# A change to a kernel

A Trainium2 kernel in raw Bass. Each change is traced through the code before it is run; then its result is given, and at the end why.

## The inputs

From the reference program:

~~~python
D_MODEL = 2048
BATCH = 1
SEQ = 256
DEPTH = 1
MIX_WIDTH = D_MODEL
RWKV_WIDTH = MIX_WIDTH // 2
RWKV_HEAD = 64
RWKV_HEADS = RWKV_WIDTH // RWKV_HEAD
DECAY_LORA = 64
AAA_LORA = 64
GATE_LORA = 160
RWKV_LN_EPS = 64e-5
ATT_WIDTH = MIX_WIDTH - RWKV_WIDTH
ATT_HEAD = 128
ATT_HEADS = ATT_WIDTH // ATT_HEAD
ATT_KV_HEADS = 2
IDX_HEADS = 16
IDX_HEAD = 64
TOPK_MAX = 256
Q_BLOCK = 128
ROPE_THETA = 500000.0
N_MEM = 256
CROSS_HEADS = 4
CROSS_HEAD = 128
D_FF = 4 * D_MODEL
NORM_EPS = 1e-5
RWKV_SPLITS = (RWKV_WIDTH, RWKV_WIDTH, RWKV_WIDTH, DECAY_LORA, AAA_LORA, GATE_LORA)
ATT_SPLITS = (ATT_WIDTH, ATT_KV_HEADS * ATT_HEAD, ATT_KV_HEADS * ATT_HEAD,
              IDX_HEADS * IDX_HEAD, IDX_HEAD, IDX_HEADS)
RWKV_COLS = sum(RWKV_SPLITS)
ATT_COLS = sum(ATT_SPLITS)
IN_COLS = RWKV_COLS + ATT_COLS
GRID_W = 64
CTX_LEN = 256
N_MIXERS = 3
N_MOD = 6
EPS = 1e-6
NEG_INF = -1e30
D_FF_2 = 5632
FFN_CONV = 3
CHUNK = 128
A_WIDTH = 2 * D_MODEL
A_GROUPS = 16
NA_HEADS = 16
def setup_inputs(seed=0):
    out = dict(first_inputs(seed))
    for name, value in second_inputs(seed + 1).items():
        if name != "x":
            out[name + "_2"] = value
    return out
def setup_inputs(seed=0):
    import zlib
    import numpy as np
    out = dict(_drawn_inputs(seed))
    spreads = {}
    factors = {'a0': 3.11,
     'k_k': 3.615,
     'lnx_w': 5.928,
     'lnx_b': 6.297,
     'norm_cross': 8.0,
     'norm_mem': 8.0,
     'norm_mlp': 7.546,
     'ffn_conv_b_2': 5.219}
    for name, (base, spread) in spreads.items():
        noise = np.random.default_rng([zlib.crc32(name.encode()), seed]).standard_normal(out[name].shape)
        drawn = base * np.exp(spread * noise) if base else spread * noise
        out[name] = jnp.asarray(drawn.astype(out[name].dtype))
    for name, factor in factors.items():
        out[name] = (out[name] * factor).astype(out[name].dtype)
    return out
~~~

## The kernel

This version passes the check below. Parts that the changes do not touch are left out, as marked.

~~~python
from contextlib import ExitStack
import numpy as np
import concourse.bass as bass
from concourse import mybir
F32 = mybir.dt.float32
F32R = mybir.dt.float32r
I32 = mybir.dt.int32
U8 = mybir.dt.uint8
ALU = mybir.AluOpType
ACT = mybir.ActivationFunctionType
AX_X = mybir.AxisListType.X
P = 128
T = 256
D = 2048
DC = D // P
RW = 1024
RWT = RW // P
CH = 64
# ... lines 19 to 28 left out
IDX_SCALE = 16 ** -0.5 * 64 ** -0.5
# ... lines 30 to 34 left out
for _name, _w in [("spare", 24), ("norm_mix", DC), ("norm_cross", DC), ("norm_mem", DC), ("norm_mlp", DC), ("norm_final", DC),
                  ("norm_g0", DC), ("norm_g1", DC), ("final_g", DC), ("c", DC), ("ada_b", 96), ("g_v", AWC),
                  ("conv", FF2C * 8), ("mu", 27), ("w0", RWT), ("a0", RWT), ("k_k", RWT), ("k_a", RWT),
                  ("r_k", RWT), ("lnx_w", RWT), ("lnx_b", RWT), ("inv_freq", 2), ("i64", CH),
                  ("omu", 27)]:
# ... lines 40 to 47 stand in the diff
TW = T + 1
C_ID, C_ONES, C_BLK1, C_BLK64, C_ROPE, C_ROPEI, C_DUP, C_DUPR = range(8)
class Steps:
    def __init__(self, sems, names):
        self.sems, self.names, self.next = sems, names.split(), [0] * len(sems)
    def wait(self, eng, g, i, name):
        eng.wait_ge(self.sems[g], len(self.names) * i + self.names.index(name) + 1)
# ... lines 55 to 58 left out
def make_mixers(nc, at, sem, A, K, e):
    proj, par, col, one, ps, ident, act_in = (e[x] for x in "proj par col one ps ident act_in".split())
    apart, preload = e["apart"], e["preload"]
    O1, O2, O3 = e["O_HI"], e["O_ACT"] + 16 * K, e["O_KV"]
# ... lines 63 to 112 left out
    OW = e["O_ACT"] + 16 * K
# ... lines 114 to 116 left out
    kd = at("kd", [P, 2, T], OW + 8 * K)
# ... lines 118 to 122 left out
    bias = at("bias", [P, 384], e["O_HL"] + 8 * K)
    wi = at("wi", [P, 2, 16], e["O_HL"] + 9 * K + 512)
# ... lines 125 to 141 left out
    swapped, kd_in, rt_zero = [sem(f"swapped{g}") for g in range(4)], sem("kd_in"), sem("rt_zero")
    SWAPPED = {}
# ... lines 144 to 148 left out
    pre_d, pre_a, tab_p = sem("pre_d"), sem("pre_a"), sem("tab_p")
    scored = lambda *js: "".join(f"a{j}{hd}{b} " for j in js for hd in range(2) for b in range(2))
    ID = Steps([sem("index_d")], "r0u r0t r0q r1u r1t r1q ki1 ki2 ki3 wi z r2u r2t r2q " + scored(0) + "r3u r3t r3q " +
# ... lines 152 to 158 left out
    HD = Steps([sem("att_d")], "".join(softmax(k) for k in range(4)) + "rc0 rc1 rc2 rc3 " + "".join(
        (softmax(k + 4) if k < 4 else "") + (f"rc{k + 3} " if 1 <= k < 5 else "") + f"lo{k} " for k in range(8)))
# ... lines 161 to 165 left out
    def sync(sp):
        for g in lanes:
            sp.wait_ge(YD.sems[g], RWKV_ALL)
    def loads(act):
        act.dma_start(blk[:, :, :], A["const"][:, C_BLK1:C_BLK1 + 2, :]).then_inc(mk_in, 16)
        act.dma_start(mk[:, :, :], A["masks"]).then_inc(mk_in, 16)
    def late_loads(act):
        act.dma_start(lwa0[:, :, :, :], A["lora"][0:2].rearrange("n p b c -> p n b c")).then_inc(lw_in, 16)
# ... lines 174 to 181 stand in the diff
    by_head = lambda x: x.rearrange("p (b h f) -> p h b f", b=2, h=2)
    def swap_rows(eng, name, tile):
        g, half, starts = SWAPPED[name][0], 8 if name[0] == "r" else 16, (0, CH) if name[0] == "r" else (0,)
        for a in starts:
            for to, fr in ((a, a + half), (a + half, a)):
                eng.dma_start(rt[g % 2][to:to + half, :, :], proj[fr:fr + half, tile:tile + 2, 1:TW]).then_inc(swapped[g], 16)
    def early_swaps(sp, stream):
        stream(0, 16)
# ... lines 190 to 198 stand in the diff
        swap_rows(sp, "r1", T_QI + 2)
    def gpsimd(pool):
        k = [0]
        def link(ins):
# ... lines 203 to 205 left out
        two_pi = 2 * np.pi
        c1 = 6.28125
        c2 = float(np.float32(two_pi - c1))
        c3 = float(two_pi - c1 - np.float64(np.float32(two_pi - c1)))
        magic = 12582912.0
        for x in (rt[0], rt[1], kd):
# ... lines 212 to 218 left out
        evacuated = lambda n: pool.wait_ge(e["evac_done"], 8 + 4 * n)
        def swap_halves(name, tile, last):
            ID.wait(pool, 0, 0, last)
# ... lines 222 to 261 left out
    def bank(i, g, what):
        return ps[:, BANKS[i > 0][what](g), :]
# ... lines 264 to 414 left out
    def index_scalar(act, n):
# ... lines 416 to 429 left out
        if n == 70:
            ID.wait(act, 0, 0, "k0q")
            act.wait_ge(e["sh_done"], MIXED.index(T_K + 1) + 1)
# ... lines 433 to 452 left out
    def index_vector(dve, n):
        def d(name, ins, chain=False):
            ID.done(ins, 0, name)
            if chain:
                ID.wait(dve, 0, 0, name)
# ... lines 458 to 465 left out
        def add_scores(j):
            IA.wait(dve, 0, 0, f"rl{j}")
            for hd in range(2):
                for b in range(2):
                    s = slice(0, P) if b == 0 else slice(P, 384)
                    d(f"a{j}{hd}{b}", dve.scalar_tensor_tensor(sc[:, s], rel[j % 2][:, hd, s], wi[:, b, 2 * j + hd:2 * j + hd + 1],
                                                               sc[:, s], ALU.mult, ALU.add), b == 1)
        if n == 30:
            IA.wait(dve, 0, 0, "s3")
            rope("r0", T_QI, 2)
        if n == 31:
            rope("r1", T_QI + 2, 2)
        if n == 32:
            dve.wait_ge(kd_in, 96)
            d("ki1", dve.tensor_tensor(kd[:, 0, :], kd[:, 0, :], tab[:, 2, :], ALU.mult))
            d("ki2", dve.tensor_tensor(kd[:, 1, :], kd[:, 1, :], tab[:, 3, :], ALU.mult), True)
# ... lines 482 to 488 stand in the diff
                                        (48, "q1", T_Q + 2, 0), (54, "q2", T_Q + 4, 0), (56, "q3", T_Q + 6, 0)):
            if n == at_n:
                rope(name, tile, table)
        for at_n, js in ((39, (0,)), (41, (1, 2)), (47, (3,)), (49, (4, 5)), (55, (6,)), (57, (7,))):
# ... lines 493 to 495 left out
        if n == 62:
            rope("k0", T_KA, 0)
        if n >= 64:
            select(dve, n - 64)
        if n == 72:
            dve.wait_ge(mk_in, 32)
            dve.tensor_scalar(omka, col("k_a", 0, RWT), -1.0, 1.0, ALU.mult, ALU.add).then_inc(pre_d, 1)
# ... lines 503 to 513 left out
        if n == 88:
            dve.wait_ge(e["sh_done"], MIXED.index(T_R + 1) + 1)
            bonus_d(dve, 0)
        if n == 94:
            dve.wait_ge(e["sh_done"], MIXED.index(T_V + 1) + 1)
# ... lines 519 to 521 left out
    def select(dve, n):
        def jd(name, ins, chain=False):
# ... lines 524 to 537 left out
        if n == 18:
            JD.wait(dve, 0, 0, "r71")
            jd("eq", dve.tensor_scalar(bias[:, :], wk[:, :], -3e38, None, ALU.is_equal), True)
            jd("bi", dve.tensor_scalar(bias[:, :], bias[:, :], 1e30, -1e30, ALU.mult, ALU.add))
    def index_tensor(pe, g, s):
        def scores(j):
            o = score_bank(j)
            for b in range(2):
                for hd in range(2):
                    q = slice(CH * hd, CH * hd + CH)
                    ins = pe.matmul(ps[:, o + hd, b * P:b * P + P * (b + 1)], proj[q, T_QI + j, 1 + b * P:1 + (b + 1) * P],
                                    ki2[q, 0:P * (b + 1)], start=True, stop=True)
            IT.done(ins, 0, f"h{j}")
# ... lines 551 to 556 stand in the diff
        if (g, s) == (4, 0):
            ID.wait(pe, 0, 0, "wi")
        if (g, s) == (4, 3):
            evacuated(4)
# ... lines 561 to 586 left out
        if (g, s) == (7, 3):
            evacuated(7)
            for v in range(2):
                for b in range(2):
                    ins = pe.transpose(ps[:, 1, (2 * v + b) * P:(2 * v + b + 1) * P],
                                       proj[:, T_VA + v, 1 + b * P:1 + (b + 1) * P], ident[:, :])
            IT.done(ins, 0, "vt")
# ... lines 594 to 600 stand in the diff
            norm_k_t(pe, 0)
            lora_t(pe, 0)
            gate_t(pe, 0)
        if (g, s) == (10, 0):
# ... lines 605 to 618 left out
    def pd(dve, i, g, name, ins, chain=False):
# ... lines 620 to 654 left out
    def decayed_d(dve, i, which=lanes):
# ... lines 656 to 663 left out
    def grown_d(dve, i, which=lanes):
# ... lines 665 to 671 left out
    def vector(dve, split_first):
# ... lines 673 to 677 left out
        def cd(i, g, name, ins, chain=False):
# ... lines 679 to 725 left out
        def yd_(i, g, name, ins, chain=False):
# ... lines 727 to 729 left out
        def mean(i):
# ... lines 731 to 734 left out
            for g in lanes:
                YT.wait(dve, g, i, "mu")
# ... lines 737 to 757 left out
                yd_(i, g, "lo", dve.tensor_tensor(act_in[:, n, T:2 * T], yq[g][:, :], act_in[:, n, 0:T].bitcast(F32),
                                                  ALU.subtract))
        def hd_(name, ins, chain=False):
# ... lines 761 to 833 left out
    rows = lambda c: slice(CH * c, CH * c + CH)
# ... lines 835 to 878 left out
    def turn_t(pe, i, which=lanes):
# ... lines 880 to 894 left out
    def tensor(pe):
# ... lines 896 to 898 left out
        def chunk_products(i):
            for g in lanes:
# ... lines 901 to 904 left out
                if i == 0 and g:
                    pe.wait_ge(e["evac_done"], e["p_done"])
# ... lines 907 to 954 left out
        def applied(i):
# ... lines 956 to 983 left out
            for g in lanes:
                for step, c, hd in [(0, 1, 0), (0, 2, 0), (0, 1, 1), (0, 2, 1)] + [
                        (step, c, hd) for cs_ in ((0, 1), (2,)) for step in (1, 2) for hd in range(2) for c in cs_]:
                    o, b, f = rows(c % 2), c // 2, rows(hd)
                    bank, n_at = 4 * g + (0 if c == 1 else 3), (1, 1, 2)[c] * CH
# ... lines 989 to 1103 left out
        for k in range(8):
# ... lines 1105 to 1107 left out
            if k >= 2:
                HD.wait(pe, 0, 0, f"lo{k - 2}")
# ... lines 1110 to 1113 left out
    return dict(sync=sync, early_swaps=early_swaps, gpsimd=gpsimd, scalar=scalar, vector=vector, tensor=tensor, loads=loads,
                late_loads=late_loads, lora_act=lora_act, index_scalar=index_scalar,
                index_vector=index_vector, index_tensor=index_tensor, lo=HD.sems[0], lo_all=len(HD.names))
# ... lines 1117 to 1160 left out
def mu_of(j):
    return max((t, j - t + MU_OF[t]) for t in MU_OF if t <= j)[1]
def staged(t, *stages):
    for s, f in enumerate(stages):
        if t >= s and f:
            f(t - s)
    if t == 3:
        for q in range(1, len(stages)):
            for s in range(q, len(stages)):
                if stages[s]:
                    stages[s](3 - (s - q))
class Lin:
# ... lines 1173 to 1178 left out
    def group(self, i, g):
        return self.g0 + i * len(self.lens) + g
    def tile(self, i, g, t):
        return 4 * self.group(i, g) + t
    def bank(self, g, t):
        return 4 * ((self.g0 + g) % 2) + t
def build(nc, A, out):
# ... lines 1186 to 1194 left out
    def at(name, shape, off, dt=F32, end=None):
        size = 4
        for d in shape[1:]:
            size *= d
# ... lines 1199 to 1205 stand in the diff
    h = at("h", [P, DC, T], 0)
    raw = at("raw", [P, RING, SLOT], O_RAW)
    whi = at("whi", [P, RING, SLOT], O_HI, F32R)
    wlo = at("wlo", [P, RING, SLOT], O_LO, F32R)
    xn = at("xn", [P, DC, 2 * T], O_XN, F32R)
    act_in = at("act_in", [P, DC, 2 * T], O_ACT, F32R)
    proj = at("proj", [P, NT, TW], O_P)
    kv = at("kv", [P, 8, T], O_KV)
    adaw = at("adaw", [P, 2, SLOT], O_ADA)
    par = at("par", [P, NPAR], O_PAR)
    hl = at("hl", [P, 4, T], O_TMP)
    tt = at("tt", [P, 4, T], O_TMP + 4 * K)
# ... lines 1218 to 1222 left out
    zero = at("zero", [P, 1], O_TMP + 11 * K + 576)
# ... lines 1224 to 1251 left out
    ps = ctx.enter_context(nc.psum_tensor("ps", [P, 8, 512], F32))
    def col(name, j=0, n=1):
        c = COL[name] + j
        return par[:, bass.ds(c, n)] if not isinstance(c, int) else par[:, c:c + n]
# ... lines 1256 to 1258 left out
    for name, it, lens in [("w_in", 6, [8, 8]), ("mix_out", 1, [8] * 4), ("kv", 1, [8, 8]), ("q", 1, [8]),
                           ("o", 1, [2] * 4), ("mlp", 4, [8] * 8), ("a_v", 4, [8, 8]), ("a_uo", 2, [8] * 8),
                           ("ffn", 2, [8] * 12), ("ffn_tail", 1, [8] * 6 + [6] * 4)]:
# ... lines 1262 to 1276 left out
    hi_done, lo_done, slot_used, tile_done, hl_done, evac_done = sems(
# ... lines 1278 to 1320 left out
    mixer = make_mixers(nc, at, sem, A, K, dict(O_HI=O_HI, O_ACT=O_ACT, O_KV=O_KV, proj=proj, par=par,
                                                col=col, one=one, ps=ps, ident=ident, act_in=act_in,
                                                evac_done=evac_done, apart=apart, preload=preload, memx=memx, mem_in=mem_in, par_in=par_in,
                                                O_HL=O_TMP, O_RAW=O_RAW, O_ADA=O_ADA, xn_ready=xn_ready, sh_done=sh_done,
# ... lines 1325 to 1329 left out
    def tile_wait(eng, lin, i, g, t):
        if t < 3:
            eng.wait_ge(tile_done, 3 * lin.group(i, g) + t + 1)
        else:
            eng.wait_ge(slot_used, lin.slot(i, lin.ends[g]) + RING)
# ... lines 1335 to 1338 left out
    def cross_scalar(act, split):
        split(0, 0)
        preload(act, ACT.Exp)
        for k in range(6):
            if k < 4:
                XD.wait(act, 0, 0, f"ng{k}")
                for b in range(2):
                    XA.done(act.activation(sx[:, k, b, :], sx[:, k, b, :], ACT.Exp,
                                           bias=stx[:, k, b:b + 1], accum_out=stx[:, k, 2 + b:3 + b]), 0, f"e{k}{b}")
# ... lines 1348 to 1390 left out
    def cross_tensor(pe):
# ... lines 1392 to 1405 left out
        for k in range(4):
# ... lines 1407 to 1409 left out
            if k >= 2:
                XD.wait(pe, 0, 0, f"lo{k - 2}")
# ... lines 1412 to 1420 left out
    def rstd_scalar(act):
        preload(act, ACT.Sqrt)
        act.wait_ge(v_summed, 2)
        act.activation(avs[:, 2, :], avs[:, 1, :], ACT.Sqrt, scale=-2.0).then_inc(v_root, 1)
        act.wait_ge(v_summed, 6)
        act.wait_ge(mix_in, 32)
        for k in range(4):
            w = slice(4 * k, 4 * k + 4)
            act.activation(wsr[0][:, w, :], wst[:, w, :], ACT.Copy, scale=avs[:, 3, 0:1]).then_inc(w_scaled, 1)
# ... lines 1430 to 1457 left out
    def mixing(pe, g, s):
# ... lines 1459 to 1465 left out
        pe.wait_ge(evac_done, 8 + 4 * (uo.g0 + g))
# ... lines 1467 to 1474 left out
    def _(sp):
        for q in range(4):
            sp.dma_start(h[:, 4 * q:4 * q + 4, :], A["xT"][:, 4 * q:4 * q + 4, :]).then_inc(x_in[q], 16)
        def load(n, r):
            sp.wait_ge(lo_done, n + 1)
            sp.dma_start(raw[:, r, :], A["stream"][bass.ds(n, 1), :, :].rearrange("a p c -> (a p) c"))\
              .then_inc(w_landed[r], 16)
        def load_ada(m, r):
            sp.wait_ge(ada_sum, m + 1)
# ... lines 1484 to 1495 left out
        sp.wait_ge(mixer["lo"], mixer["lo_all"])
# ... lines 1497 to 1511 left out
        sp.wait_ge(mixed, 16)
        stream_with_ada(uo.n0 + 64, ADA_MLP + ADA_V, ADA_V)
        stream(L["ffn"].n0, NSLOT)
        for q in range(4):
            sp.wait_ge(fin_done, 4 * q + 4)
            sp.dma_start(out[:, 4 * q:4 * q + 4, :], fin[:, 4 * q:4 * q + 4, :]).then_inc(out_in, 16)
        sp.wait_ge(out_in, 64)
    @block.gpsimd
    def _(pool):
        pool.memset(proj[:, :, 0:1], 0.0).then_inc(cols_zero, 1)
        pool.memset(zero[:, :], 0.0).then_inc(cols_zero, 1)
        pool.memset(ones[:, :], 1.0).then_inc(cols_zero, 1)
        def sum_squares(nm):
# ... lines 1525 to 1527 left out
            if nm == "mem":
                pool.wait_ge(stat_done, 1)
                pool.sem_inc(ss_done, 1)
# ... lines 1531 to 1542 left out
        mixer["gpsimd"](pool)
        pool.memset(gq[:, 0, :], 1.0).then_inc(gq_done, 1)
        pool.tensor_tensor(gq[:, 1, :], col("norm_final", 0, DC), col("norm_final", 0, DC), ALU.mult).then_inc(gq_done, 1)
# ... lines 1546 to 1550 left out
    def _(act):
        act.dma_start(par[:, :], A["par"]).then_inc(par_in, 16)
        act.dma_start(ident[:, :], A["const"][:, C_ID, :]).then_inc(const_in, 16)
        mixer["loads"](act)
        loop = looped(act)
        def split(lin):
            def f(i, p):
                r = p % RING
                act.wait_ge(w_landed[r], 16 * (lin.n0 // 4 + i * (lin.S // 4) + p // 4 + 1))
# ... lines 1560 to 1569 stand in the diff
                    act.wait_ge(ss_done, n0 + j - 3)
                act.activation(dst[:, j % 4, :], src[:, j, :], ACT.Square).then_inc(sq_done, 1)
        def norm(nm):
            n = 2 if nm == "final" else 1
            y, x = (nx[:, 1, :], nx[:, 0, :]) if nm in ("mem", "cross") else (nt[:, 2:2 + n, :], nt[:, 0:n, :])
            act.wait_ge(rt_done, NORM[nm] + n)
            act.activation(y, x, ACT.Sqrt, scale=-2.0).then_inc(rs_done, n)
        def prepare(nm, shift=None, chunks=range(DC), ahead=None):
            dst, x = act_in if nm == "cross" else xn, sqm if nm == "mem" else tt
            for j in chunks:
                if ahead and j in range(3, 14, 2) and (nm == "mix" or j > 4):
                    ahead(0, (j + 1) // 2)
                act.wait_ge(xp_done, XP[nm] + j + 1)
                b = zero[:, :] if shift is None else mod[:, shift + j:shift + j + 1]
                act.activation(dst[:, j, 0:T], x[:, j % 4, :], ACT.Identity, bias=b).then_inc(xh_done, 1)
        def residual(nm, i, down):
            def f(g):
                def q(t):
# ... lines 1588 to 1591 left out
                    act.activation(tt[:, t, :], h[:, j, :], ACT.Square).then_inc(sq_done, 1)
                    if nm == "mlp" and j < 12:
                        if j >= 4:
                            act.wait_ge(ss_done, SQ_AT[nm] + 2 * (j - 4) + 2)
                        act.activation(tg[:, t, :], h[:, j, :], ACT.Square, scale=col("norm_final", j)).then_inc(sq_done, 1)
                return q
            return f
        def high_square(i, m):
            act.wait_ge(r_done, AI["mlp"] + 16 * i + m + 1)
            act.activation(act_in[:, m, 0:T], tt[:, m % 4, :], ACT.Square)
            act.activation(tt[:, m % 4, :], tt[:, m % 4, :], ACT.Square).then_inc(ah_done, 1)
        def high(nm, i, m):
            act.wait_ge(r_done, AI[nm] + 16 * i + m + 1)
            act.activation(act_in[:, m, 0:T], tt[:, m % 4, :], ACT.Copy).then_inc(ah_done, 1)
        def run(nm, evac, aside=None, early=None):
            lin = L[nm]
            schedule(unrolled if nm in ("w_in", "a_v", "a_uo") else loop, lin.iters, lin.lens, split(lin), lambda i, g, t: evac(lin, i, g, t),
                     primed(nm), split(L[AHEAD[nm]]) if nm in AHEAD and nm not in LATE else None, aside, nm in TAIL_FIRST, early,
# ... lines 1610 to 1612 left out
        for q in range(4):
            act.wait_ge(x_in[q], 16)
            squares(h, tt, 0, range(4 * q, 4 * q + 4))
        split(L["w_in"])(0, 0)
        norm("mix")
        split(L["w_in"])(0, 1)
        prepare("mix", ahead=split(L["w_in"]))
        act.wait_ge(par_in, 16)
        def w_in(lin, i, g, t):
            def before(t):
                j = 8 * i + 4 * g + t
                if j in MIXED:
                    c = MIXED.index(j)
# ... lines 1626 to 1634 stand in the diff
                mixer["lora_act"](act)
            if n == 60:
                mixer["late_loads"](act)
            mixer["index_scalar"](act, n)
        run("w_in", w_in, index)
        mixer["scalar"](act, split(L["mix_out"]))
        act.wait_ge(mixer["lo"], mixer["lo_all"])
        act.dma_start(one(cbc[:, :, :]), A["crow"].to_broadcast([P, D])).then_inc(c_in, 16)
# ... lines 1643 to 1650 left out
        run("mix_out", lambda lin, i, g, t: staged(t, lambda t: half(lin, i, g, t), residual("mix_out", i, 0)(g)),
# ... lines 1652 to 1657 left out
        def values(lin, b):
            if b > 1:
                return
            if b == 0:
                act.wait_ge(tile_done, 3 * lin.group(0, 1) + 3)
            else:
                act.wait_ge(slot_used, lin.slot(0, lin.ends[1]) + RING)
            act.activation(vx[:, :, b, :], ps[:, lin.bank(1, 2 * b), :].rearrange("p (a c) -> p a c", a=4), ACT.Copy)\
               .then_inc(evac_done, 2)
            act.sem_inc(hl_done, 2)
# ... lines 1668 to 1675 left out
        def gained(i, p):
# ... lines 1677 to 1681 left out
            for j in range(j0, j0 + 4):
                act.wait_ge(evac_done, L["o"].tile(0, j // 4, j % 4) + 9)
                act.activation(xn[:, j, 0:T], h[:, j, :], ACT.Identity, bias=zero[:, :], scale=col("norm_mlp", j)).then_inc(xh_done, 1)
            squares(h, tt, SQ["mlp"][0], range(j0, j0 + 4))
        run("o", lambda lin, i, g, t: None, gained)
        act.sem_inc(hl_done, 16)
# ... lines 1688 to 1703 left out
        def a_v(lin, i, g, b):
# ... lines 1705 to 1707 left out
            if b == 0:
                act.wait_ge(tile_done, 3 * lin.group(i, g) + 3)
# ... lines 1710 to 1712 left out
            act.activation(v, ps[:, lin.bank(g, 2 * b), :].rearrange("p (a c) -> p a c", a=2), ACT.Gelu_apprx_tanh)\
               .then_inc(evac_done, 2)
            act.wait_ge(evac_done, lin.tile(i, g, 2 * b + 1) + 9)
            act.activation(tt[:, 2 * b:2 * b + 2, :], v, ACT.Square, accum_out=ssq[:, b, o:o + 1]).then_inc(v_done, 1)
        run("a_v", a_v)
        act.sem_inc(hl_done, 32)
        rstd_scalar(act)
        def a_uo(lin, i, g, t):
            def gelu(t):
                act.wait_ge(evac_done, lin.tile(i, g, t) + 9)
                act.activation(tt[:, t, :], tt[:, t, :], ACT.Gelu_apprx_tanh).then_inc(g_done, 1)
# ... lines 1724 to 1730 left out
        def ffn(nm, up):
            def f(lin, i, g, t):
# ... lines 1733 to 1735 left out
                def middle(t):
                    act.wait_ge(evac_done, lin.tile(i, g, t) + 9)
# ... lines 1738 to 1756 left out
    def _(dve):
        dve.sem_inc(lo_done, RING)
        dve.sem_inc(evac_done, 8)
        dve.sem_inc(ada_sum, 4)
# ... lines 1761 to 1770 left out
        def sum_ada(n):
            q, half, r = n // 2, n % 2, n % 4
            dve.wait_ge(ada_landed[r], 16 * (n // 4) + 16)
            if half:
                dve.wait_ge(ada_sum, n + 4)
            dve.tensor_tensor_reduce(ada_land[r], ada_land[r], cbc[:, half, :], 1.0,
                                     mod[:, q:q + 1] if half else col("ada_b", q), ALU.mult, ALU.add, mod[:, q:q + 1])\
               .then_inc(ada_sum, 1)
        def sum_two_slots_on(n0):
            def f(i, p):
                if p % 2 and p < 67:
                    if p == 5:
# ... lines 1783 to 1791 stand in the diff
            b = stat_bank[nm]
            if nm in norm_after:
                dve.wait_ge(evac_done, 8 + 4 * norm_after[nm])
            wide = nm in ("mem", "cross")
# ... lines 1796 to 1802 left out
            ins = dve.tensor_scalar(half_x if n == 1 else nt[:, 0, :], x, -0.5 / D, -0.5 * eps, ALU.mult, ALU.add)
            if n == 1:
                ins.then_inc(rt_done, 1)
            else:
                ins.then_inc(rstd_done, 1)
                links[0] += 1
                link(dve.tensor_scalar(nt[:, 6, :], ps[:, b:b + 2, 1], -0.5 / D, None, ALU.mult))
# ... lines 1810 to 1818 left out
        def prepare(nm, src, gain, shift=None, chunks=range(DC), ahead=None):
            dst, x = act_in if nm == "cross" else xn, sqm if nm == "mem" else tt
# ... lines 1821 to 1825 left out
            for j in chunks:
                r = rstd[:, :] if nm in ("mem", "cross") else scale_of(nm)
                if j == 0 and nm in SPREADS:
                    dve.wait_ge(spread_done, SPREADS.index(nm) + 1)
# ... lines 1830 to 1842 left out
        def residual(nm, i, down, gate=None):
            def f(g):
                def q(t):
# ... lines 1846 to 1853 left out
                    dve.wait_ge(evac_done, L[nm].tile(i, g, t) + 9)
# ... lines 1855 to 1866 left out
        def run(nm, evac, aside=None, early=None):
            lin = L[nm]
            schedule(unrolled if nm in ("w_in", "mlp", "a_v", "a_uo") else loop, lin.iters, lin.lens, split(lin), lambda i, g, t: evac(lin, i, g, t),
                     primed(nm), split(L[AHEAD[nm]]) if nm in AHEAD and nm not in LATE else None, aside, nm in TAIL_FIRST, early,
# ... lines 1871 to 1874 left out
        norm("mix", EPS_1)
        split(L["w_in"])(0, 0)
        prepare("mix", h, lambda j: col("norm_mix", j), ahead=split(L["w_in"]))
        dve.wait_ge(cols_zero, 2)
        dve.tensor_scalar(col("omu", 0, 27), col("mu", 0, 27), -1.0, 1.0, ALU.mult, ALU.add).then_inc(omu_done, 1)
        dve.wait_ge(omu_done, 1)
        def w_in(lin, i, g, t):
            def mix(t):
# ... lines 1883 to 1892 stand in the diff
        dve.wait_ge(mem_in, 16)
        def mem_norm(i, p):
            if p == MEM_AT:
                norm("mem", EPS_1)
            if MEM_AT < p <= MEM_AT + DC:
                prepare("mem", memx, lambda j: col("norm_mem", j), None, [p - MEM_AT - 1])
        run("mix_out", lambda lin, i, g, t: residual("mix_out", i, 0)(g)(t), mem_norm)
        def cross_norm(i, p):
            if p == CROSS_AT:
                norm("cross", EPS_1)
            if CROSS_AT < p <= CROSS_AT + DC // 2:
                prepare("cross", h, lambda j: col("norm_cross", j), None,
# ... lines 1905 to 1907 left out
        dve.wait_ge(evac_done, 8 + 4 * L["o"].g0)
        cross_vector(dve, split(L["o"]))
        def o(lin, i, g, t):
            j = 4 * g + t
            tile_wait(dve, lin, i, g, t)
            dve.tensor_tensor(h[:, j, :], h[:, j, :], ps[:, lin.bank(g, t), 0:T], ALU.add).then_inc(evac_done, 1)
# ... lines 1914 to 1924 left out
        dve.sem_inc(xp_done, 16)
        for k in range(4, 8):
            split(L["mlp"])(0, k)
        def mlp(lin, i, g, t):
            def up(t):
# ... lines 1930 to 1932 left out
                dve.wait_ge(evac_done, lin.tile(i, g, t) + 9)
# ... lines 1934 to 1940 left out
        def beside_mlp(i, p):
            if (i, p) == (0, 8):
                norm("mlp", EPS_1)
            if (i, p) == (0, 9):
                dve.wait_ge(spread_done, SPREADS.index("mlp") + 1)
# ... lines 1946 to 1949 left out
        def modulation(n, gain, nm):
            dve.wait_ge(ada_sum, 4 + n)
            dst = 96 if nm == "g0" else 96 + DC
# ... lines 1953 to 1957 left out
        dve.tensor_tensor(nfg[:, :], mod[:, 96:96 + DC], col("norm_final", 0, DC), ALU.mult).then_inc(mod_done, 1)
# ... lines 1959 to 1971 left out
        def a_uo(lin, i, g, t):
# ... lines 1973 to 1975 left out
            def times_s(t):
# ... lines 1977 to 1980 left out
                dve.tensor_tensor(tt[:, t, :], tt[:, t, :], v, ALU.mult).then_inc(r_done, 1)
# ... lines 1982 to 1996 left out
        def ffn(nm, up):
            def f(lin, i, g, t):
# ... lines 1999 to 2001 left out
                def z(t):
                    add(lin, i, g, t, zc[:, t, 1:T + 1])
# ... lines 2004 to 2013 left out
                def product(t):
                    if t >= 2:
# ... lines 2016 to 2019 left out
                        dve.tensor_tensor(tt[:, m % 4, :], yc[:, t - 2, :], yc[:, t, :], ALU.mult).then_inc(r_done, 1)
                def lo(t):
                    if t >= 2:
                        low(nm, i, 2 * g + t - 2)
                staged(t, z, taps, product, lo)
# ... lines 2025 to 2028 left out
        for j in range(DC):
            if j == 0:
                dve.wait_ge(spread_done, SPREADS.index("out") + 1)
            dve.scalar_tensor_tensor(fin[:, j, :], h[:, j, :], col("final_g", j), scale_of("out"), ALU.mult, ALU.mult)\
               .then_inc(fin_done, 1)
# ... lines 2034 to 2040 stand in the diff
                                 x[:, 2 * s + c, :], start=s + c == 0, stop=stop)
            def narrow(s, c, t):
                return pe.matmul(ps[:, lin.bank(g, t), 0:T], wlo[:, (p0 + s) % RING, c * 512 + t * P:c * 512 + (t + 1) * P],
                                 x[:, 2 * s + c, 0:T], start=False, stop=False)
# ... lines 2045 to 2051 stand in the diff
                if aside:
                    aside(g, s)
                pe.wait_ge(hi_done, lin.slot(i, p0 + s) + 1)
# ... lines 2055 to 2061 stand in the diff
                if lin is not L["w_in"]:
                    if s % 2:
                        narrows(s - 1)
                        narrows(s)
# ... lines 2066 to 2068 left out
                    narrows(s)
            s = n - 1
            if aside:
                aside(g, s)
# ... lines 2073 to 2085 stand in the diff
            for s in range(n):
                r = (p0 + s) % RING
                pe.wait_ge(lo_done, lin.slot(0, p0 + s) + 1 + RING)
                for t in range(4):
                    if s == 0:
                        pe.wait_ge(evac_done, lin.tile(0, g, t) + 1)
                    out = ps[:, lin.bank(g, t), 0:T]
                    for c in range(2):
                        kc, w = 2 * s + c, slice(c * 512 + t * P, c * 512 + (t + 1) * P)
# ... lines 2095 to 2097 left out
                    if s == n - 1 and t < 3:
                        ins.then_inc(tile_done, 1)
                ins.then_inc(slot_used, 1)
        def group_by_token(lin, i, g, ready):
            p0 = lin.ends[g] - lin.lens[g]
            for s in range(lin.lens[g]):
                r = (p0 + s) % RING
                pe.wait_ge(lo_done, lin.slot(i, p0 + s) + 1 + RING)
                for c in range(2):
                    kc = 2 * s + c
                    first, last = kc == 0, kc == 2 * lin.lens[g] - 1
                    if ready:
                        pe.wait_ge(xn_ready, ready + kc + 1)
                    w = slice(c * 512, (c + 1) * 512)
                    for b in range(2):
                        if first:
                            pe.wait_ge(evac_done, lin.tile(i, g, 2 * b + 1) + 1)
                        out = ps[:, lin.bank(g, 2 * b), :]
                        hi, lo = (xn[:, kc, k * T + b * P:k * T + (b + 1) * P] for k in range(2))
# ... lines 2117 to 2119 left out
                        if last and b == 0:
                            ins.then_inc(tile_done, 3)
                ins.then_inc(slot_used, 1)
        def run(nm, x, ready, aside=None):
# ... lines 2124 to 2130 left out
        def stat(nm, after=None):
            b = stat_bank[nm]
            pe.wait_ge(ss_done, SQ[nm][1] - (0 if nm in ("mem", "cross") else 4))
            if after is not None:
                pe.wait_ge(evac_done, 4 * after + 2)
# ... lines 2136 to 2168 left out
        for _ in range(20):
            pe.matmul(ps[:, stat_bank["mix"] + 2, 0:P], ones[:, :], ones[:, :], start=True, stop=True)
        for j in range(DC):
            pe.wait_ge(sq_done, j + 1)
            for c in range(2):
                ins = pe.matmul(ps[:, stat_bank["mix"] + c, 0:1], tt[:, j % 4, c * P:(c + 1) * P], ones[:, 0:1],
                                start=j == 0, stop=j == DC - 1)
            ins.then_inc(stat_done if j == DC - 1 else ss_done, 1)
        pe.wait_ge(const_in, 16)
        spread("mix")
        lin = L["w_in"]
# ... lines 2180 to 2186 stand in the diff
                pe.wait_ge(mixer["lo"], mixer["lo_all"] - 1)
            if (g, s) == (0, 7):
                pe.wait_ge(mixer["lo"], mixer["lo_all"])
            if (g, s) == (1, 2):
                pe.wait_ge(evac_done, 9 + L["mix_out"].tile(0, 0, 1))
# ... lines 2192 to 2195 left out
        def cross_norm(g, s):
            if (g, s) == (0, 5):
                stat("cross", L["kv"].group(0, 1))
        group(L["kv"], 0, 0, xn, (xn_ready, XP["mem"]), cross_norm)
# ... lines 2200 to 2202 left out
        pe.wait_ge(evac_done, 8 + 4 * L["o"].g0)
# ... lines 2204 to 2207 left out
        def mlp_norm(i):
            def f(g, s):
                if (i, g, s) == (0, 0, 4):
                    pe.wait_ge(evac_done, 8 + 4 * L["mlp"].g0)
# ... lines 2212 to 2217 left out
        lin = L["mlp"]
# ... lines 2219 to 2224 left out
        lin = L["a_v"]
# ... lines 2226 to 2228 left out
        for i in range(uo.iters):
            for g in range(8):
                group(uo, i, g, xn if g < 4 else act_in, (ai_ready, AI["a_uo"] + 16 * i) if g == 4 else None,
# ... lines 2232 to 2240 left out
    ctx.close()
def _chunks(v):
    return np.asarray(v, np.float32).reshape(-1, P).T
def _slots(w, groups):
# ... lines 2245 to 2251 stand in the diff
    return outs
def _plain(w, c0=0, n=None, r0=0, r1=None):
    n = w.shape[1] if n is None else n
    return _slots(w[r0:r1], [[(c, c + 512)] for c in range(c0, c0 + n, 512)])
# ... lines 2256 to 2268 stand in the diff
    s += _plain(f["w_o_cross"][0])
    up, down = f["w_up"][0], f["w_down"][0]
    for q in range(4):
        s += _plain(up, D * q, D)
        s += _plain(down, r0=D * q, r1=D * q + D)
    a_in, a_out = f["a_w_in_2"][0], f["a_w_out_2"][0]
    s += _plain(a_in, 4096, 4096)
    for q in range(2):
        s += _plain(a_in, D * q, D)
        s += _plain(a_out, r0=D * q, r1=D * q + D)
    fu, fd = f["ffn_w_up_2"][0], f["ffn_w_down_2"][0]
    for a, b in ((0, 2048), (2048, 4096), (4096, FF2)):
        s += _slots(fu, [[(c, c + 256), (FF2 + c, FF2 + c + 256)] for c in range(a, b, 256)])
        s += _plain(fd, r0=a, r1=b)
    stream = np.concatenate(s, 0)
    ada = np.ascontiguousarray(f["ada_w_2"][0].reshape(2, SLOT, 96, P).transpose(2, 0, 3, 1)).reshape(192, P, SLOT)
    par = np.zeros((P, NPAR), np.float32)
# ... lines 2286 to 2297 left out
    mu = f["rwkv_mu"][0]
# ... lines 2299 to 2303 left out
    for q, (width, half) in enumerate(((128, 16), (64, 8))):
# ... lines 2305 to 2333 left out
    tiles = lambda w: w.reshape(w.shape[0], RWT, P).transpose(1, 0, 2)
# ... lines 2335 to 2345 left out
def kernel(**inputs):
# ... lines 2347 to 2350 left out
    A = {k: nc.dram_tensor(f"in_{k}", v.shape, mybir.dt.from_np(v.dtype), kind="ExternalInput").ap()
# ... lines 2352 to 2357 left out
~~~

## The check

Each version is built for the chip and then run in the instruction-level simulator with its race detector on. The run must end, and the outputs must be finite and agree with the reference within bounds. A version can fail by a data race, a semaphore race, a deadlock, NaN or inf, wrong values, a read of memory that it has not written, or a refusal by the build. The simulator fills memory that was never written with NaN and refuses most reads of bytes that still belong to an earlier tile.

## Change 1, to the kernel above

~~~diff
--- before.py
+++ after.py
@@ -40,8 +40,9 @@
     COL[_name] = _n
     _n += _w
 NPAR = _n
-NT = 48
-T_LORA, T_KI, T_QI, T_Q, T_KA, T_VA, T_K, T_R, T_V = 0, 3, 4, 12, 20, 22, 24, 32, 40
+NT = 47
+T_LORA, T_QI, T_Q, T_KA, T_VA, T_K, T_R, T_V = 0, 3, 11, 19, 21, 23, 31, 39
+T_KI, R_KI, R_WI = 2, 32, 96
 MU_OF = {T_R: 0, T_K: 8, T_V: 16, T_LORA: 24}
 MIXED = [0, 1, 2] + list(range(T_K, NT))
 C_HALF = float(np.exp(-0.5))
@@ -174,8 +175,8 @@
     def lora_act(act):
         act.wait_ge(e["sh_done"], 3)
         act.activation(proj[0:64, T_LORA, 1:TW], proj[0:64, T_LORA, 1:TW], ACT.Tanh).then_inc(pre_a, 1)
-        act.activation(proj[:, T_LORA + 1:T_LORA + 3, 1:TW], proj[:, T_LORA + 1:T_LORA + 3, 1:TW], ACT.Sigmoid)\
-           .then_inc(pre_a, 1)
+        act.activation(proj[:, T_LORA + 1, 1:TW], proj[:, T_LORA + 1, 1:TW], ACT.Sigmoid).then_inc(pre_a, 1)
+        act.activation(proj[0:32, T_LORA + 2, 1:TW], proj[0:32, T_LORA + 2, 1:TW], ACT.Sigmoid).then_inc(pre_a, 1)
     tiles = lambda n: (proj[:, T_R + n, 1:TW], proj[:, T_K + n, 1:TW], proj[:, T_V + n, 1:TW])
     chunks = lambda x: x.rearrange("p (c t) -> p c t", t=CH)
     swap = lambda x: x.rearrange("p (b c t) -> p c b t", b=2, c=2)
@@ -190,9 +191,9 @@
         sp.wait_ge(rt_zero, 3)
         sp.wait_ge(e["evac_done"], 8 + 4)
         for a in (0, CH):
-            sp.dma_start(kd[a:a + CH, 0, :], proj[0:CH, T_KI, 1:TW]).then_inc(kd_in, 16)
+            sp.dma_start(kd[a:a + CH, 0, :], proj[R_KI:R_KI + CH, T_KI, 1:TW]).then_inc(kd_in, 16)
             for to, fr in ((0, 8), (8, 0)):
-                sp.dma_start(kd[a + to:a + to + 8, 1, :], proj[fr:fr + 8, T_KI, 1:TW]).then_inc(kd_in, 16)
+                sp.dma_start(kd[a + to:a + to + 8, 1, :], proj[R_KI + fr:R_KI + fr + 8, T_KI, 1:TW]).then_inc(kd_in, 16)
         stream(16, 28)
         sp.wait_ge(e["evac_done"], 8 + 8)
         swap_rows(sp, "r0", T_QI)
@@ -482,7 +483,7 @@
             d("ki3", dve.tensor_tensor(ki2[:, :], kd[:, 0, :], kd[:, 1, :], ALU.add))
         if n == 33:
             IT.wait(dve, 0, 0, "wt")
-            d("wi", dve.tensor_scalar(wi[:, :, :], ps[:, 3, 0:T].rearrange("p (a b) -> p a b", a=2)[:, :, 64:80], IDX_SCALE,
+            d("wi", dve.tensor_scalar(wi[:, :, :], ps[:, 3, 0:T].rearrange("p (a b) -> p a b", a=2)[:, :, R_WI:R_WI + 16], IDX_SCALE,
                                       None, ALU.mult))
             d("z", dve.memset(sc[:, :], 0.0), True)
         for at_n, name, tile, table in ((38, "r2", T_QI + 4, 2), (40, "r3", T_QI + 6, 2), (46, "q0", T_Q, 0),
@@ -551,6 +552,7 @@
         evacuated = lambda n: pe.wait_ge(e["evac_done"], 8 + 4 * n)
         if (g, s) == (3, 2):
             evacuated(3)
+            pe.wait_ge(pre_a, 3)
             for b in range(2):
                 ins = pe.transpose(ps[:, 3, b * P:(b + 1) * P], proj[:, T_KI, 1 + b * P:1 + (b + 1) * P], ident[:, :])
             IT.done(ins, 0, "wt")
@@ -594,7 +596,6 @@
         if (g, s) == (8, 0):
             IA.wait(pe, 0, 0, "vt")
         if (g, s) == (9, 3):
-            pe.wait_ge(pre_a, 2)
             pe.wait_ge(mk_in, 32)
             pe.wait_ge(lw_in, 16)
             evacuated(9)
@@ -1199,7 +1200,7 @@
         assert off + size <= (room if end is None else end), (name, off, size)
         return nc.alloc_sbuf_tensor_at(name, shape, dt, offset=base + off)
     O_RAW, O_HI, O_LO, O_XN, O_ACT, O_P = 16 * K, 32 * K, 48 * K, 64 * K, 96 * K, 128 * K
-    O_KV = O_P + (NT * TW * 4 + 31) // 32 * 32
+    O_KV = O_P + (48 * TW * 4 + 31) // 32 * 32
     O_ADA = O_KV + 8 * K
     O_PAR = O_ADA + 8 * K
     O_TMP = O_PAR + (NPAR * 4 + 31) // 32 * 32
@@ -1560,10 +1561,10 @@
                 act.wait_ge(slot_used, lin.slot(i, p) + 1)
                 act.activation(whi[:, r, :], raw[:, r, :], ACT.Copy).then_inc(hi_done, 1)
             return f
-        def half(lin, i, g, t):
-            tile_wait(act, lin, i, g, t)
+        def half(lin, i, g, t, last=False):
+            tile_wait(act, lin, i, g, 3 if last else t)
             act.wait_ge(evac_done, lin.tile(i, g, t) + 5)
-            act.activation(hl[:, t, :], ps[:, lin.bank(g, t), T:2 * T], ACT.Copy).then_inc(hl_done, 1)
+            act.activation(hl[:, t, :], ps[:, lin.bank(g, t), T:2 * T], ACT.Copy).then_inc(hl_done, 2 if last else 1)
         def squares(src, dst, n0, chunks=range(DC)):
             for j in chunks:
                 if j >= 4:
@@ -1626,9 +1627,14 @@
                     if c >= 4:
                         act.wait_ge(sh_done, c - 3)
                     act.wait_ge(evac_done, lin.tile(i, g, t) + 9)
-                    act.activation(tt[:, c % 4, :], proj[:, j, 0:T], ACT.Identity, bias=zero[:, :], scale=col("mu", mu_of(j)))\
+                    r = slice(0, R_KI if j == T_KI else P)
+                    act.activation(tt[r, c % 4, :], proj[r, j, 0:T], ACT.Identity, bias=zero[r, :], scale=col("mu", mu_of(j))[r])\
                        .then_inc(mb_done, 1)
-            staged(t, lambda t: half(lin, i, g, t), before)
+            def high_half(t):
+                j = 8 * i + 4 * g + t
+                if j < NT:
+                    half(lin, i, g, t, j == NT - 1)
+            staged(t, high_half, before)
         def index(i, p):
             n = 16 * i + p
             if n == 20:
@@ -1783,9 +1789,9 @@
                         sum_ada(n0 + 32 * i)
                     sum_ada(n0 + 32 * i + (p - 3) // 2)
             return f
-        def add(lin, i, g, t, dst):
+        def add(lin, i, g, t, dst, count=1):
             dve.wait_ge(hl_done, lin.tile(i, g, t) + 1)
-            dve.tensor_tensor(dst, ps[:, lin.bank(g, t), 0:T], hl[:, t, :], ALU.add).then_inc(evac_done, 1)
+            dve.tensor_tensor(dst, ps[:, lin.bank(g, t), 0:T], hl[:, t, :], ALU.add).then_inc(evac_done, count)
         def norm(nm, eps, eps_then=None):
             n = 1 if eps_then is None else 2
             dve.wait_ge(stat_done, NORM[nm] + n)
@@ -1883,10 +1889,15 @@
                 j = 8 * i + 4 * g + t
                 if j in MIXED:
                     dve.wait_ge(mb_done, MIXED.index(j) + 1)
-                    x = proj[:, j, 1:TW]
-                    dve.scalar_tensor_tensor(x, x, col("omu", mu_of(j)), tt[:, MIXED.index(j) % 4, :], ALU.mult, ALU.add)\
+                    r = slice(0, R_KI if j == T_KI else P)
+                    x = proj[r, j, 1:TW]
+                    dve.scalar_tensor_tensor(x, x, col("omu", mu_of(j))[r], tt[r, MIXED.index(j) % 4, :], ALU.mult, ALU.add)\
                        .then_inc(sh_done, 1)
-            staged(t, lambda t: add(lin, i, g, t, proj[:, 8 * i + 4 * g + t, 1:TW]), mix)
+            def whole(t):
+                j = 8 * i + 4 * g + t
+                if j < NT:
+                    add(lin, i, g, t, proj[:, j, 1:TW], 2 if j == NT - 1 else 1)
+            staged(t, whole, mix)
         run("w_in", w_in, lambda i, p: mixer["index_vector"](dve, 16 * i + p))
         dve.wait_ge(sh_done, len(MIXED))
         mixer["vector"](dve, split(L["mix_out"]))
@@ -2034,7 +2045,7 @@
     @block.tensor
     def _(pe):
         pe.sem_inc(slot_used, RING)
-        def group(lin, i, g, x, ready, aside=None):
+        def group(lin, i, g, x, ready, aside=None, tiles=4):
             p0, n = lin.ends[g] - lin.lens[g], lin.lens[g]
             def wide(s, c, t, stop=False):
                 return pe.matmul(ps[:, lin.bank(g, t), :], whi[:, (p0 + s) % RING, c * 512 + t * P:c * 512 + (t + 1) * P],
@@ -2045,7 +2056,7 @@
             def narrows(s):
                 pe.wait_ge(lo_done, lin.slot(i, p0 + s) + 1 + RING)
                 for c in range(2):
-                    for t in range(4):
+                    for t in range(tiles):
                         ins = narrow(s, c, t)
                 ins.then_inc(slot_used, 1)
             for s in range(n - 1):
@@ -2055,7 +2066,7 @@
                 for c in range(2):
                     if ready:
                         pe.wait_ge(ready[0], ready[1] + 2 * s + c + 1)
-                    for t in range(4):
+                    for t in range(tiles):
                         if s + c == 0:
                             pe.wait_ge(evac_done, lin.tile(i, g, t) + 1)
                         wide(s, c, t)
@@ -2073,13 +2084,13 @@
             pe.wait_ge(lo_done, lin.slot(i, p0 + s) + 1 + RING)
             if ready:
                 pe.wait_ge(ready[0], ready[1] + 2 * n)
-            for t in range(4):
+            for t in range(tiles):
                 narrow(s, 0, t)
                 narrow(s, 1, t)
                 wide(s, 0, t)
                 ins = wide(s, 1, t, True)
-                if t < 3:
-                    ins.then_inc(tile_done, 1)
+                if t < tiles - 1:
+                    ins.then_inc(tile_done, 1 if t < tiles - 2 else 5 - tiles)
             ins.then_inc(slot_used, 1)
         def group_one_sum(lin, g, x):
             p0, n = lin.ends[g] - lin.lens[g], lin.lens[g]
@@ -2180,7 +2191,7 @@
         for i in range(lin.iters):
             for g in range(2):
                 group(lin, i, g, xn, (xn_ready, XP["mix"]) if i + g == 0 else None,
-                      lambda g, s: mixer["index_tensor"](pe, 2 * i + g, s))
+                      lambda g, s: mixer["index_tensor"](pe, 2 * i + g, s), min(4, NT - 8 * i - 4 * g))
         mixer["tensor"](pe)
         def mem_norm(g, s):
             if (g, s) == (0, 0):
@@ -2245,7 +2256,7 @@
     rows = w.shape[0]
     outs = []
     for cols in groups:
-        parts = [w[:, a:b] if b > a else np.zeros((rows, a - b), w.dtype) for a, b in cols]
+        parts = [w[:, a:b] for a, b in cols]
         g = np.concatenate(parts, 1) if len(parts) > 1 else parts[0]
         assert g.shape[1] == 512, g.shape
         outs.append(g.reshape(rows // 256, 2, P, 512).transpose(0, 2, 1, 3).reshape(rows // 256, P, SLOT))
@@ -2256,13 +2267,9 @@
 def _arrays(x):
     f = {k: np.asarray(v) for k, v in x.items()}
     w_in = f["w_in"][0]
-    lo = 3072
-    z = lambda n: (n, 0)
-    groups = [[(512 * g, 512 * g + 512)] for g in range(6)]
-    groups += [[(3360 + 512 * g, 3872 + 512 * g)] for g in range(5)]
-    groups += [[(lo, lo + 128), (lo + 128, lo + 256), (lo + 256, lo + 288), z(96), (5920, 6000), z(48)]]
-    groups = [groups[11]] + groups[9:11] + groups[6:8] + [groups[8]] + groups[2:4] + groups[0:2] + groups[4:6]
-    s = _slots(w_in, groups)
+    spans = [(3072, 3328), (3328, 3360), (5920, 6000), (16, 0), (4896, 5920), (3360, 4384), (4384, 4896), (1024, 2048),
+             (0, 1024), (2048, 3072), (128, 0)]
+    s = _plain(np.concatenate([w_in[:, a:b] if b > a else np.zeros((D, a - b), w_in.dtype) for a, b in spans], 1))
     s += _plain(f["w_mix_out"][0])
     s += _plain(f["w_kv_cross"][0])
     s += _plain(f["w_q_cross"][0])
~~~

### Trace

1. Inventory.
- Constants: `NT` 48→47; `T_KI`=2 shares a tile with the last LoRA columns (`R_KI`=32, `R_WI`=96); the QI, Q, KA, VA, K, R and V bases drop by one.
- `lora_act`: two Sigmoids, the second on rows 0:32; `pre_a` now reaches 3.
- `kd` DMAs read rows from 32; `wi` reads transposed columns 96:112 of PSUM bank 3.
- PE: `pre_a` wait added at (3, 2), removed at (9, 3).
- `O_KV` keeps a literal 48.
- `half`, `add`: a last tile with double counts on `hl_done` and `evac_done`.
- `before`, `mix`: rows 0:32 for tile 2; tile 47 is skipped.
- `group`: a `tiles` count, `tile_done` steps changed.
- `_slots`, `_arrays`: column spans concatenated, zero columns moved.

2. Weight columns. The span widths are 256, 32, 80, 16, 1024, 1024, 512, 1024, 1024, 1024, 128, which sum to 6144 = 12 groups of 512. Columns 0..255 are tiles 0 and 1. Tile 2 has 32 LoRA columns, 80 from 5920, and 16 zeros. Index keys (5920..5983) get rows 32..95, index weights (5984..5999) rows 96..111. These match `R_KI` and `R_WI`. QI takes tiles 3..10, Q 11..18, KA 19..20, VA 21..22, K 23..30 (columns 1024..2047), R 31..38 (0..1023), V 39..46, zeros 47. All match the constants. `(16, 0)` and `(128, 0)` give `a - b` = 16 and 128. Whether an omitted line of `_arrays` still uses `lo` or `z` cannot be seen.

3. Mixing indices. `MIXED` is 0, 1, 2 and 23..46, 27 entries as before, so `dve.wait_ge(sh_done, len(MIXED))` still waits for 27. `mu_of(2)` = 26, `mu_of(23)` = 8, `mu_of(31)` = 0, `mu_of(46)` = 23. Each is right for the K=8, R=0, V=16, LoRA=24 bases.

4. Are tile 2's index rows spoiled by the token mix? Both `before` and `mix` use `r = slice(0, R_KI ...)`, so rows 32..127 keep the plain projection. Operands `proj[r]`, `tt[r]`, `zero[r]` and the `[r]` of `col` all start at partition 0 with 32 rows. DVE's two SBUF tensors therefore start in the same quadrant, and the held and hang clauses of the Trainium skill's VectorE page are not met by this instruction. The Sigmoid covers `proj[0:32, T_LORA + 2, ...]`, again leaving the keys alone.

5. Does the `kd` DMA race with those writes? It waits for `evac_done` 12, which is 8 plus tiles 0..3, so the adds are complete. It reads partitions 32..95 and 32..47 within them; mix and Sigmoid touch 0..31. The bytes are disjoint, with no order needed. The partition moves go through dim 0 on both sides.

6. The transpose does read all 128 rows of tile 2, rows 0..31 included. Its order comes from `pe.wait_ge(pre_a, 3)`: `lora_act` waits `sh_done` 3 and then issues three increments on one FIFO engine. The value 3 needs the tile-2 Sigmoid complete. Could it deadlock? ACT runs `lora_act` at n = 20, while PE's (3, 2) belongs to slot 16+8+2 = 26. ACT at 20 needs `sh_done` 3, from group 0, whose DVE mixes need only ACT's `before` of group 0. Nothing waits on slot 26, so PE is released.

7. Removed wait at (9, 3): `lora_t` and `gate_t` read the activated tiles. PE already passed `pre_a` 3 in program order at (3, 2), stronger than the old 2. Their bodies are omitted. If `gate_t` contracts 128 rows, rows 32+ are finite and its padded weights would have to be zero; if it contracts 32, nothing changes. Any further `pre_a` user in omitted code cannot be judged.

8. Moved reads of evacuated tiles. Every base moves earlier by one, so an old group wait still covers it. `r0` reads tiles 3, 4 and `r1` tiles 5, 6 after `evac_done` 16, which covers 0..7. V-attention tiles 21, 22 lie in group 5, and (7, 3) waits `evacuated(7)`, covering 0..27. `T_K + 1` = 24 is in group 6 as 25 was; `T_R + 1` = 32 in group 8; `T_V + 1` = 40 in group 10. The DVE self-waits at n = 88 and 94 stay behind the same groups.

9. Tile 23 is now mixed in group 5 at t=3, with c=3 and slot `tt[3]`. ACT waits `evac_done` 32, given by DVE's `whole(3)`. DVE's flush then waits `mb_done` 4, given by that ACT instruction. No cycle. c=4 (tile 24) needs `sh_done` 1, long met. Whether an omitted mixer buffer shares `tt[3]` around then is not visible; the printed `bias` and `wi` start at 8K and 9K+512, past `tt` at 4K..8K.

10. Last group, i=5, g=1: `min(4, 47-40-4)` = 3. `tile_done` gets 1 at t=0, and `5 - tiles` = 2 at t=1, total 3, so later groups' `3 * group + t + 1` thresholds hold. For four tiles the steps are 1, 1, 5-4=1, unchanged. ACT's t=0 waits 34 and gets it at t=0's last matmul. t=1 waits 35, met only when the count jumps 34→36 at t=1's completion. The skill's TensorE page says matmuls complete in order. Tile t=2 has no `tile_done`, and `half` uses `tile_wait(..., 3)`, which is the `slot_used` of the group's end, incremented by `wide(s, 1, 2, True)`.

11. Does the `slot_used` wait hang ACT? Already t=0 requires the last slot's hi and lo splits, and the t loop in that slot has no wait inside. PE finishes t=2 unaided.

12. Counts for tile 46. ACT waits `evac_done` 51 (tile 42 added). `hl_done` goes 46→48; DVE waits 47. `evac_done` goes 54→56; ACT's `before` for 46 waits 55, met at 56 only after the add. Then `mix(2)` runs; the flush call `mix(3)` has j=47, absent from `MIXED`, and `whole(3)`/`high_half(3)` are skipped. The next linear's tile 48 waits `hl_done` 49, and its tile 55 in bank 7 waits `evac_done` 56. Both fit.

13. Bank 7 in group 11 is neither written nor read. Its next writers in the mixer wait `p_done`, and `mix_out` uses tile waits. No read of unwritten PSUM appears. Accumulation in banks 4..6 keeps `start=s + c == 0`.

14. Space: `proj` loses one row of 1028 bytes, while `O_KV` stays put through the literal 48, so later offsets do not move and no overlap arises. The largest `proj` index is 46.

15. Weighing. No printed line shows a fault. Residual doubt lies in omitted users of `pre_a`, in `tt[3]` timing and in the gate product's body. The riskiest new access is the whole-tile transpose of tile 2 beside its mixed rows, closed by `pe.wait_ge(pre_a, 3)`. The forecast is that the version will pass.

Verdict before the run: it passes the check (chance of passing: 87 in 100).

### Result

The version passed the check. It also gave the right result on a Trainium2 chip.

## Why change 1 passed

A near version failed with a semaphore race:

~~~text
SemaphoreRace: DVE (I-7762) waits for semaphore $116 hl_done >= 47, which can be met by Activation (I-2016) (incremented it to 47) and also by Activation (I-2020) (incremented it to 48): on hardware the wait may pass after either.
~~~

From that version to this one:

~~~diff
--- before.py
+++ after.py
@@ -1565,5 +1565,5 @@
             tile_wait(act, lin, i, g, 3 if last else t)
             act.wait_ge(evac_done, lin.tile(i, g, t) + 5)
-            act.activation(hl[:, t, :], ps[:, lin.bank(g, t), T:2 * T], ACT.Copy).then_inc(hl_done, 1)
+            act.activation(hl[:, t, :], ps[:, lin.bank(g, t), T:2 * T], ACT.Copy).then_inc(hl_done, 2 if last else 1)
         def squares(src, dst, n0, chunks=range(DC)):
             for j in chunks:
@@ -1635,6 +1635,4 @@
                 if j < NT:
                     half(lin, i, g, t, j == NT - 1)
-                else:
-                    act.sem_inc(hl_done, 1)
             staged(t, high_half, before)
         def index(i, p):
@@ -1792,7 +1790,7 @@
                     sum_ada(n0 + 32 * i + (p - 3) // 2)
             return f
-        def add(lin, i, g, t, dst):
+        def add(lin, i, g, t, dst, count=1):
             dve.wait_ge(hl_done, lin.tile(i, g, t) + 1)
-            dve.tensor_tensor(dst, ps[:, lin.bank(g, t), 0:T], hl[:, t, :], ALU.add).then_inc(evac_done, 1)
+            dve.tensor_tensor(dst, ps[:, lin.bank(g, t), 0:T], hl[:, t, :], ALU.add).then_inc(evac_done, count)
         def norm(nm, eps, eps_then=None):
             n = 1 if eps_then is None else 2
@@ -1899,7 +1897,5 @@
                 j = 8 * i + 4 * g + t
                 if j < NT:
-                    add(lin, i, g, t, proj[:, j, 1:TW])
-                else:
-                    dve.sem_inc(evac_done, 1)
+                    add(lin, i, g, t, proj[:, j, 1:TW], 2 if j == NT - 1 else 1)
             staged(t, whole, mix)
         run("w_in", w_in, lambda i, p: mixer["index_vector"](dve, 16 * i + p))
~~~

The easiest break is the missing tile 47. Later linears still count four tiles per group, so `hl_done` and `evac_done` must each rise by one for a tile that nobody copies or adds. The near version gave that count with a separate `act.sem_inc(hl_done, 1)`. Its message says the DVE wait for 47, tile 46's wait in `add`, can be met by I-2016 (to 47) or by I-2020 (to 48). Tiles 0 to 45 raise `hl_done` once each, to 46, so by the code's order I-2016 is the tile 46 copy and I-2020 the bare increment.

The PSUM skill page gives the rule: a sequencer instruction waits only for dispatch of earlier engine work, so its increment may fire before the copy completes. DVE could then add a stale `hl[:, 2, :]`.

Here `.then_inc(hl_done, 2 if last else 1)` puts both counts on the copy: 46 goes to 48 only at its completion. On the DVE side, `2 if j == NT - 1 else 1` does the same for `evac_done`, 54 to 56, against ACT's wait for 55 before it reads tile 46. A race from the DVE side's bare increment alone is not run.

On PE, `5 - tiles` gives 2 on tile 45's last matmul, so `tile_done` goes 34 to 36, and tile 46 waits on `slot_used`.

The trace in hindsight. The forecast was right. Step 12 decided it: its values 46 to 48 and 54 to 56 against waits of 47 and 55 recount correctly. It checked that the counts fit, but did not say why the extra count must not be able to come before the copy's own, which is what the near version's race shows. Step 7 left the gate product and other users of `pre_a` open, step 9 left buffers near `tt[3]`, step 2 left unseen lines of `_arrays`, and step 13 leaned on partly omitted mixer code for bank 7. The pass in the simulator settles these for the checker; the right result on the chip agrees for the run made there.

To carry over. When a change drops a tile but later waits keep the old numbering, check that the missing count rides on the completion of a real engine instruction or is ordered after the increments or the wait it could disturb, and is not a separate `sem_inc` that may fire before the preceding copy or add completes.
